# A change to a kernel

A Trainium2 kernel in Tile. Each change is traced through the code before it is run; then its result is given, and at the end why.

## The inputs

From the reference program:

~~~python
D_MODEL = 1024
BATCH = 1
SEQ = 256
DEPTH = 2
GRID_W = 64
CTX_LEN = 256
N_MIXERS = 4
Q_BLOCK = 128
ROPE_BASE = 10000.0
EPS = 1e-6
ADA_CHUNKS = 6
RET_HEADS = 4
RET_DK = D_MODEL // RET_HEADS
RET_DV = 2 * RET_DK
RET_CHUNK = 128
DIFF_HEADS = 8
DIFF_DH = D_MODEL // (2 * DIFF_HEADS)
DIFF_DV = 2 * DIFF_DH
NA_HEADS = 16
NA_DH = D_MODEL // NA_HEADS
NA_WIN_H = 8
NA_WIN_W = 16
MLA_HEADS = 16
MLA_Q_RANK = 256
MLA_KV_RANK = 128
MLA_NOPE = 64
MLA_ROPE = 32
MLA_V = 64
MLA_QK = MLA_NOPE + MLA_ROPE
FFN_HIDDEN = -(-8 * D_MODEL // (3 * 256)) * 256
HEAD_DIM = 64
ROT_DIM = HEAD_DIM // 4
ROPE_THETA = 500000.0
A_Q_HEADS = 8
A_KV_HEADS = 2
A_WINDOW = 128
B_GROUPS = ((128, 1), (512, 4), (2048, 16))
N_B_GROUPS = 3
B_HEADS_PER_GROUP = 4
D_FF = 4 * D_MODEL
PLE_DIM = 256
N_BRANCHES = 2
LN_EPS = 1e-5
DEEPNORM_ALPHA = (2 * DEPTH) ** 0.25
DEEPNORM_BETA = (8 * DEPTH) ** -0.25
A_Q_W = A_Q_HEADS * HEAD_DIM
A_KV_W = A_KV_HEADS * HEAD_DIM
B_W = B_HEADS * HEAD_DIM
def setup_inputs(seed=0):
    out = dict(first_inputs(seed))
    for name, value in second_inputs(seed + 1).items():
        if name != "x":
            out[name + "_2"] = value
    return out
def setup_inputs(seed=0):
    import zlib
    import numpy as np
    out = dict(_drawn_inputs(seed))
    spreads = {}
    factors = {'ret_norm_g': 8.0,
     'diff_q_norm_g': 8.0,
     'diff_k_norm_g': 8.0,
     'diff_lambda': 8.0,
     'diff_subln_g': 28.014,
     'b_gate_2': 8.0,
     'a_sink_2': 59.026,
     'w_branch_a_2': 3.319,
     'w_branch_b_2': 4.367,
     'b_ple_gate_2': 5.841}
    for name, (base, spread) in spreads.items():
        noise = np.random.default_rng([zlib.crc32(name.encode()), seed]).standard_normal(out[name].shape)
        drawn = base * np.exp(spread * noise) if base else spread * noise
        out[name] = __import__('jax').numpy.asarray(drawn.astype(out[name].dtype))
    for name, factor in factors.items():
        out[name] = (out[name] * factor).astype(out[name].dtype)
    return out
~~~

## The kernel

This version passes the check below. Parts that the changes do not touch are left out, as marked.

~~~python
import math
from contextlib import ExitStack
import concourse.bass as bass
import concourse.tile as tile
from concourse import bass_isa, mybir
from concourse._compat import with_exitstack
F32 = mybir.dt.float32
F32R = mybir.dt.float32r
BF16 = mybir.dt.bfloat16
AF = mybir.ActivationFunctionType
OP = mybir.AluOpType
AX = mybir.AxisListType
PSUM = bass.MemoryType.PSUM
D = 1024
RMS_EPS = 1e-6
LN_EPS = 1e-5
ALPHA = 4.0 ** 0.25
FFN = 2816
DFF = 4096
LAMBDA_INIT = 0.8 - 0.6 * math.exp(-0.3)
class Act:
    def __init__(self, hi, lo):
        self.hi, self.lo = hi, lo
@with_exitstack
def tile_blocks(ctx: ExitStack, tc: tile.TileContext, a, out, stop=None):
    nc = tc.nc
    pe, act, dve, pool = nc.tensor, nc.scalar, nc.vector, nc.gpsimd
    wp = ctx.enter_context(tc.tile_pool(name="weights", bufs=1))
    st = ctx.enter_context(tc.tile_pool(name="state", bufs=1))
    tp = ctx.enter_context(tc.tile_pool(name="temps", bufs=1))
    dr = ctx.enter_context(tc.tile_pool(name="dram", bufs=1, space=bass.MemoryType.DRAM))
    pp = ctx.enter_context(tc.tile_pool(name="psum", bufs=4, space=PSUM))
    SIZES = {"C0": 1024, "C1": 512, "P8": 2048, "P4": 1024, "D4": 1024, "G0": 1024, "G1": 1024}
# ... lines 34 to 37 left out
    def slot(tag, dt=F32R):
        return st.tile([128, SIZES[tag]], dt, tag=tag, name=tag)
    def t2(dt=F32):
        return tp.tile([128, 512], dt, tag="t2", name="t2", bufs=4)
    def tiny(n):
        if n > 8:
            return tp.tile([128, 16], F32, tag="tw", name="tw", bufs=2)[:, 0:n]
        return tp.tile([128, 8], F32, tag="ti", name="ti", bufs=20)[:, 0:n]
    def acc(rows=128, cols=512):
        return pp.tile([128, 512], F32, tag="acc", name="acc")[:rows, :cols]
    def sc(rows=128, cols=512):
        return pp.tile([128, 512], F32, tag="sc", name="sc", bufs=2)[:rows, :cols]
    def tr(cols=512):
        return pp.tile([128, 512], F32, tag="tr", name="tr", bufs=2)[:, :cols]
    def ta():
        return tp.tile([128, 512], F32, tag="ta", name="ta", bufs=4)
    def f(ap):
        return ap.bitcast(F32)
    def mm3(ps, lh, ll, rh, rl, start, stop):
        pe.matmul(ps, lh, rl, start=start, stop=False)
        pe.matmul(ps, lh, rh, start=False, stop=False)
        pe.matmul(ps, ll, rh, start=False, stop=stop)
    mhalf = st.tile([128, 8], F32, name="mhalf")
    pool.memset(mhalf, -0.5)
    act.activation(tiny(8), mhalf, AF.Tanh)
    cst = st.tile([128, 192], F32, name="cst")
    act.dma_start(cst, a["cst"])
    vec = st.tile([128, 224], F32, name="vec")
    nc.sync.dma_start(vec, a["vec"])
    row = st.tile([128, 280], F32, name="row")
    ident = cst[:, 0:128]
# ... lines 69 to 71 left out
    adab = vec[:, 16:112].rearrange("p (l c k) -> p l c k", l=2, c=6)
# ... lines 73 to 75 left out
    decay, qg, kg = row[:, 0:8], row[:, 8:72], row[:, 72:136]
    subg, sink = row[:, 136:264], row[:, 264:280]
# ... lines 78 to 85 left out
    def warm(n):
        z = slot("P4", F32)
        dve.memset(z[:, 0:512], 0.0)
        p = pp.tile([128, 512], F32, tag="acc", name="acc")
        for i in range(n):
            pe.matmul(p, z[:, 0:128], z[:, 0:512], start=True, stop=True)
    warm(5)
    def rsqrt(src, n, scale, eps):
        v = tiny(8)[:, :n]
        dve.tensor_scalar(v, src, scale, eps, op0=OP.mult, op1=OP.add)
        r = tiny(8)[:, :n]
        pool.tensor_tensor(r, v, mhalf[:, :n], op=OP.pow)
        return r
    def split(src, hi, lo):
        act.activation(hi, src, AF.Copy)
        dve.tensor_sub(lo, src, f(hi))
    def raw_units(src, kc, n):
        step = 1024 // n
        for k0 in range(0, kc, step):
            kk = min(step, kc - k0)
            r = wp.tile([128, 1024], F32, tag="raw", name="raw", bufs=3)[:, :kk * n]
            piece = src[:, k0:k0 + kk]
            if len(piece.shape) == 4:
                rv = r.rearrange("p (k s n) -> p k s n", k=kk, s=piece.shape[2])
                for i in range(piece.shape[2]):
                    nc.sync.dma_start(rv[:, :, i], piece[:, :, i])
            else:
                nc.sync.dma_start(r.rearrange("p (k n) -> p k n", n=n), piece)
            yield k0, kk, r
    bg, pace = [], [0.0, 120]
    def background(name, rate, jobs):
        bg.extend((name, rate, j) for j in jobs)
    def step():
        while bg:
            try:
                with tc.high_priority(offset=-pace[1]):
                    next(bg[0][2])
                return
            except StopIteration:
                bg.pop(0)
    def require(name):
        while any(b[0] == name for b in bg):
            step()
    def split_unit(r, n):
        h = wp.tile([128, 1024], F32R, tag="wh", name="wh", bufs=4)[:, :n]
        l = wp.tile([128, 1024], F32R, tag="wl", name="wl", bufs=4)[:, :n]
        split(r, h, l)
        return h, l
    def units(src, kc, n):
        for k0, kk, r in raw_units(src, kc, n):
            pace[0] = pace[0] + bg[0][1] if bg else 0.0
            while pace[0] >= 1:
                pace[0] -= 1
                step()
            h, l = split_unit(r, kk * n)
            hv, lv = h.rearrange("p (k n) -> p k n", n=n), l.rearrange("p (k n) -> p k n", n=n)
            yield k0, kk, hv, lv
    def rows_view(w):
        return w.rearrange("(k p) n -> p k n", p=128)
    def proj_tok(src, kc, tiles, n=512, t_outer=0):
        ps = [acc(cols=n) for _ in tiles]
        held = []
        for k0, kk, h, l in units(src, kc, n):
# ... lines 149 to 160 left out
    def run(g):
        r = None
        for r in g:
            pass
        return r
    def proj_feat(src, kc, n, x, t0, t1):
        ps = [acc(cols=t1 - t0) for _ in range(n // 128)]
        for k0, kk, h, l in units(src, kc, n):
            for i, p in enumerate(ps):
                for k in range(kk):
                    kg_ = k0 + k
                    w = slice(i * 128, (i + 1) * 128)
                    xh, xl = x.hi(kg_, t0, t1), x.lo(kg_, t0, t1)
                    mm3(p, h[:, k, w], l[:, k, w], xh, xl, kg_ == 0, kg_ == kc - 1)
        return ps
# ... lines 176 to 189 left out
    def ln_stats(xt):
        bs = tiny(12).rearrange("p (a b) -> p a b", a=2)
        for hf in range(2):
            dve.bn_stats(bs[:, hf], xt[:, hf * 512:(hf + 1) * 512])
        mv = tiny(2)
        dve.bn_aggr(mv, bs)
        return mv[:, 0:1], rsqrt(mv[:, 1:2], 1, 1.0, LN_EPS)
    def ln_rows(xt):
        mean, r = ln_stats(xt)
        nb = tiny(1)
        dve.scalar_tensor_tensor(nb, mean, -1.0, r, op0=OP.mult, op1=OP.mult)
        x0, x1 = xt[:, 0:512], xt[:, 512:1024]
        act.activation(x1, x1, AF.Identity, scale=r, bias=nb)
        dve.tensor_scalar(x0, x0, mean, r, op0=OP.subtract, op1=OP.mult)
        return [x0, x1]
    def turn(xn, c):
        ps = tr()
        for i in range(2):
            for t in range(2):
                o = ((c + i) % 4) * 128
                pe.transpose(ps[:, i * 256 + t * 128:i * 256 + t * 128 + 128], xn[t][(c + i) // 4][:, o:o + 128], ident)
        return ps.rearrange("p (c t) -> p c t", c=2)
    def affine(src, c, hi, lo, sc, sh):
        v = t2().rearrange("p (c t) -> p c t", c=2)
        act.activation(v[:, 0], src[:, 0], AF.Identity, scale=sc(c), bias=sh(c))
        dve.tensor_scalar(v[:, 1], src[:, 1], sc(c + 1), sh(c + 1), op0=OP.mult, op1=OP.add)
        split(v, hi, lo)
# ... lines 217 to 230 left out
    def proj_last(src, kc, tiles, epi, feat):
        ps = [[acc(), acc()] for _ in tiles] if len(tiles) == 2 else None
        assert ps or kc == 4
        def cols(k0, k1, n):
            return units(src[:, k0:k1, n * 512:(n + 1) * 512], k1 - k0, 512)
# ... lines 236 to 241 left out
        held = [list(cols(kc - 4, kc, n)) for n in range(2)]
        for t, (x, t0) in enumerate(tiles):
# ... lines 244 to 251 left out
            epi(t, p)
    def act256(hi, lo):
        hv, lv = hi.rearrange("p (c t) -> p c t", t=256), lo.rearrange("p (c t) -> p c t", t=256)
        x = Act(lambda k, a_, b_: hv[:, k, a_:b_], lambda k, a_, b_: lv[:, k, a_:b_])
        x.hv, x.lv = hv, lv
        x.quad = lambda k, col, hi: (hv if hi else lv)[:, k:k + 4, col:col + 128]
        return x
    def to_feat(s, hi, lo):
        pt = tr()
        for i in range(4):
            pe.transpose(pt[:, i * 128:(i + 1) * 128], s[:, i * 128:(i + 1) * 128], ident)
        split(pt.rearrange("p (c t) -> p c t", c=4), hi, lo)
    mods = [st.tile([128, 6, 8, 2], F32, name=f"mods{l}") for l in range(2)]
    tc_ = tiny(16)
    act.activation(tc_, cT, AF.Tanh, scale=0.5)
    sT = st.tile([128, 16], F32, name="sT")
    dve.scalar_tensor_tensor(sT, tc_, 1.0, cT, op0=OP.add, op1=OP.mult)
    dve.tensor_scalar(sT, sT, 0.5, None, op0=OP.mult)
    sTv = sT.rearrange("p (k s) -> p k s", s=2)
    sTh, sTl = [st.tile([128, 16], F32R, name=n_) for n_ in ("sTh", "sTl")]
    split(sT, sTh, sTl)
    sThv, sTlv = [t.rearrange("p (k s) -> p k s", s=2) for t in (sTh, sTl)]
    def ada_load(q):
        w = []
        for c in range(2):
            t = slot((("A2", "A3"), ("A4", "A5"), ("A6", "P8"), ("A2", "A3"))[q][c], F32).rearrange("p (k n) -> p k n", k=8)
            for k in (0, 4):
                nc.sync.dma_start(t[:, k:k + 4], rows_view(a["ada_w"][0])[:, k:k + 4, c * D + q * 256:c * D + q * 256 + 256])
            w.append(t)
        return w
    def ada_first(q, w):
        for c in range(2):
            ps = sc(rows=2, cols=256)
            for k0 in (0, 4):
                h, l = split_unit(w[c][:, k0:k0 + 4].rearrange("p k n -> p (k n)"), 1024)
                hv, lv = [t.rearrange("p (k n) -> p k n", n=256) for t in (h, l)]
                for k in range(4):
                    mm3(ps, sThv[:, k0 + k], sTlv[:, k0 + k], hv[:, k], lv[:, k], k0 + k == 0, k0 + k == 7)
            s = t2()[0:2, 0:256]
            act.activation(s, ps, AF.Copy)
            pt = tr(cols=4).rearrange("p (k s) -> p k s", s=2)
            for k in range(2):
                pe.transpose(pt[:, k], s[:, k * 128:(k + 1) * 128], ident[0:2, 0:2])
            dve.scalar_tensor_tensor(mods[0][:, c, q * 2:q * 2 + 2], pt, float(c),
                                     adab[:, 0, c, q * 2:q * 2 + 2].unsqueeze(2).to_broadcast([128, 2, 2]),
                                     op0=OP.add, op1=OP.add)
    def ada_cols(l, c, n, streams, gates=None, scratch=None):
        ac = [tp.tile([128, 256], F32, tag="ad", name="ad", bufs=2) for _ in streams]
        lo = c * D + n * 256
        if gates:
            for s in streams:
                nc.sync.dma_start(gates[s][:, n * 256:(n + 1) * 256], a["ada_b"][l, lo:lo + 256].partition_broadcast(128))
        for k0 in range(0, 8, 2):
            r = wp.tile([128, 512], F32, tag="rb", name="rb", bufs=2)
            rv = r.rearrange("p (k n) -> p k n", n=256)
            nc.sync.dma_start(rv, rows_view(a["ada_w"][l])[:, k0:k0 + 2, lo:lo + 256])
            for k in range(2):
                for s in streams:
                    w = sTv[:, k0 + k, s:s + 1]
                    if k0 + k == 0:
                        dve.tensor_scalar(ac[s], rv[:, k], w, None, op0=OP.mult)
                    else:
                        dve.scalar_tensor_tensor(ac[s], rv[:, k], w, ac[s], op0=OP.mult, op1=OP.add)
            yield
        for s in streams:
            rt = tp.tile([128, 256], F32, tag="ar", name="ar", bufs=1)
            pool.partition_all_reduce(rt, ac[s], 128, bass_isa.ReduceOp.add)
            if scratch is not None:
                nc.sync.dma_start(scratch[:, n * 256:(n + 1) * 256], rt[0:1])
                continue
            if gates:
                g = gates[s][:, n * 256:(n + 1) * 256]
                dve.tensor_add(g, g, rt)
                continue
            rv = rt.rearrange("p (k n) -> p k n", n=128)
            dve.tensor_tensor(rv, rv, ident.unsqueeze(1).to_broadcast([128, 2, 128]), op=OP.mult)
            m = tp.tile([128, 2], F32, tag="tb", name="tb", bufs=2)
            dve.tensor_reduce(m, rv, AX.X, OP.add)
            dve.scalar_tensor_tensor(mods[l][:, c, n * 2:n * 2 + 2, s], m, 1.0 if c in (1, 4) else 0.0,
                                     adab[:, l, c, n * 2:n * 2 + 2], op0=OP.add, op1=OP.add)
    def mod_fns(l, c, s):
        return (lambda k: mods[l][:, c + 1, k, s:s + 1]), (lambda k: mods[l][:, c, k, s:s + 1])
    def modulator(l, c, xs, acts):
        norm = {}
        def epi(t):
            norm[t] = rms_rows(xs[t])
        def feat(t):
            x, col, s = acts(t)
            feat_tile(norm[t], col, x, *mod_fns(l, c, s))
        return epi, feat
    def gated(xt, ps, gate, n):
        cs = slice(n * 512, (n + 1) * 512)
        t = t2()
        dve.tensor_tensor(t, ps, gate[:, cs], op=OP.mult)
        dve.tensor_add(xt[:, cs], xt[:, cs], t)
    ropeR_c = cb0[:, 0:512].rearrange("p (t d) -> p t d", t=2)
    ropeR_s = cb0[:, 512:1024].rearrange("p (t d) -> p t d", t=2)
    def act512(hh, hl):
        hv, lv = [[t.rearrange("p (c t) -> p c t", t=512) for t in ts] for ts in (hh, hl)]
        x = Act(lambda k, p, q: hv[k // 4][:, k % 4, p:q], lambda k, p, q: lv[k // 4][:, k % 4, p:q])
        x.pair = lambda k, col, hi: (hv if hi else lv)[k // 4][:, k % 4:k % 4 + 2, col:col + 256]
        x.quad = lambda k, col, hi: (hv if hi else lv)[k // 4][:, 0:4, col:col + 128]
        return x
# ... lines 355 to 384 left out
    log_gamma = st.tile([128, 8], F32, name="log_gamma")
    dve.tensor_scalar(log_gamma, decay, 0.0, None, op0=OP.min)
    dve.scalar_tensor_tensor(log_gamma, lg_p, -2.0, log_gamma, op0=OP.mult, op1=OP.add)
    ret_gh = st.tile([128, 16], F32, name="ret_gh")
    dve.tensor_scalar(ret_gh, ret_g, 0.5, None, op0=OP.mult)
    lg256, lg_neg = [st.tile([128, 8], F32, name=n_) for n_ in ("lg256", "lg_neg")]
    dve.tensor_scalar(lg256, log_gamma, 256.0, None, op0=OP.mult)
    dve.tensor_scalar(lg_neg, log_gamma, -1.0, None, op0=OP.mult)
    def mod_first(q):
        for s in range(2):
            sc, sh = mod_fns(0, 0, s)
            for k in (2 * q,):
                affine(xT[s][:, k:k + 2], k, h0.pair(k, s * 256, True), h0.pair(k, s * 256, False), sc, sh)
# ... lines 398 to 401 left out
    def ret_qk_src(h):
        return wqk[:, :, :, h * 256:(h + 1) * 256]
    def ret_decay(h):
        dt = slot("D4", F32).rearrange("p (j i) -> p j i", j=2)
        lf, lb = log_gamma[:, h:h + 1], log_gamma[:, 4 + h:5 + h]
        v2 = lambda t: t.rearrange("p (j i) -> p j i", j=2)
        u, v = t2(), t2()
        act.activation(u, cb1, AF.Exp, scale=lf, bias=lg256[:, h:h + 1])
        act.activation(v, cb1, AF.Exp, scale=lg_neg[:, 4 + h:5 + h], bias=lg256[:, 4 + h:5 + h])
        dve.tensor_tensor(dt[:, :, 0:256], v2(u), v2(v), op=OP.add)
        u, v = t2(), t2()
        dve.tensor_scalar(u, cb1, 0.0, lf, op0=OP.max, op1=OP.mult)
        dve.tensor_scalar(v, cb1, 0.0, lg_neg[:, 4 + h:5 + h], op0=OP.min, op1=OP.mult)
        dve.tensor_add(u, u, v)
        act.activation(dt[:, :, 256:512], v2(u), AF.Exp)
        for j in range(2):
            dg = dt[:, j, 256 + j * 128:384 + j * 128]
            dve.tensor_add(dg, dg, ident)
        return dt
# ... lines 421 to 439 left out
    def ret_in(h, g=None):
        qk, qkl = slot("A0"), slot("A1")
        qkv, qklv = [t.rearrange("p (c t) -> p c t", t=512) for t in (qk, qkl)]
        ret_qk(g or proj_tok(ret_qk_src(h), 8, tok4), qkv, qklv)
        vh, vl = [slot(t).rearrange("p (t d) -> p t d", t=4) for t in ("A2", "A3")]
        ps = run(proj_tok(wr[:, :, 2048 + h * 512:2560 + h * 512], 8, tok4))
        for t in range(4):
            split(ps[t], vh[:, t], vl[:, t])
        return qkv, qklv, vh, vl
# ... lines 449 to 463 left out
    def ret_gate(h):
        sg = slot("A6", F32).rearrange("p (c t) -> p c t", c=4)
        ps = proj_feat(wr[:, :, 4096 + h * 512:4608 + h * 512], 8, 512, h0, 0, 512)
        for c in range(4):
            th = t2()
            act.activation(th, ps[c], AF.Tanh, scale=0.5)
            dve.scalar_tensor_tensor(th, th, 1.0, ps[c], op0=OP.add, op1=OP.mult)
            act.activation(sg[:, c], th, AF.Copy, scale=ret_gh[:, h * 4 + c:h * 4 + c + 1])
        return sg
    def ret_av(loc, cro, vh, vl, sg, place):
# ... lines 474 to 505 left out
        return Act(lambda k, p, q: zv[:, k, p:q], lambda k, p, q: zlv[:, k, p:q])
    def ret_out(h, z, gates):
        xs = x_lat + x_ctx
        for n in range(2):
            src = wro[:, h * 4:h * 4 + 4, n * 512:(n + 1) * 512]
            ps = run(proj_tok(src, 4, [(z, t * 128) for t in range(4)]))
            for t in range(4):
                gated(xs[t], ps[t], gates[t // 2], n)
    first = proj_tok(ret_qk_src(0), 8, tok4)
    ada_first(0, w_first[0])
    for q in range(4):
# ... lines 517 to 520 left out
        mod_first(q)
        next(first)
        if q == 1:
            nc.sync.dma_start(cb1, a["ret_cst"][:, 0:512])
            nc.sync.dma_start(cb0, a["ret_cst"][:, 512:1536])
    gates = [slot("G0", F32), slot("G1", F32)]
    background("gate", 1, [ada_cols(0, 2, n, (0, 1), gates) for n in range(4)])
    background("ffn", 0.8, [ada_cols(0, c, n, (0, 1)) for c in (3, 4) for n in range(4)])
    pend = None
    for h in range(4):
        dt = ret_decay(h)
        qk, qkl, vh, vl = ret_in(h, first if h == 0 else None)
        loc, cro = ret_scores(qk, qkl, dt)
        if pend:
            require("gate")
        if pend and h < 3:
            ret_out(h - 1, pend, gates)
        sg = ret_gate(h)
        z = ret_av(loc, cro, vh, vl, sg, ("A0", "A1") if h == 3 else ("A4", "A5"))
        if h == 3:
            ret_out(2, pend, gates)
        pend = z
    require("ffn")
    x_all = x_lat + x_ctx
    h1 = act512([slot("H0"), slot("H1")], [slot("H2"), slot("H3")])
    epi, feat = modulator(0, 3, x_all, lambda t: (h1, t, t // 2))
    def gated_all(xs, gates, epi):
        def f_(t, ps):
            for n in range(2):
                gated(xs[t], ps[n], gates[t // 2], n)
            epi(t)
        return f_
    proj_last(wro[:, 12:16], 4, [(pend, t * 128) for t in range(4)], gated_all(x_all, gates, epi), feat)
    feat(3)
    def done(name, xs):
        if stop != name:
            return False
        for t, x in enumerate(xs):
            nc.sync.dma_start(out[t * 128:(t + 1) * 128], x)
        return True
    if done("ret", x_all):
        return
    def swiglu(l, x, ntok, cols, places, xs, gates, first_split, ends):
        w1, w2 = rows_view(a["ffn_w_in"][l]), rows_view(a["ffn_w_out"][l])
        per = 2048 // ntok
        nt = ntok // 128
        for part, (c0, c1) in enumerate(cols):
            hid = [None] * (c1 - c0)
            for c in range(c0, c1, 2):
                spans = [(0, ntok)]
                if first_split and c < 2 * first_split:
                    spans = [(0, ntok // 2), (ntok // 2, ntok)]
                if (c - c0) % per == 0:
                    th, tl = [slot(p).rearrange("p (c t) -> p c t", t=ntok) for p in places[(c - c0) // per]]
                held = [[(k0, kk, h, lo) for k0, kk, h, lo in units(w1[:, :, o + c * 128:o + c * 128 + 256], 8, 256)]
                        for o in (0, FFN)]
                for s in range(2):
                    i = (c - c0) % per + s
                    hid[c - c0 + s] = (th, tl, i)
                for p, q in spans:
                    ps = [[acc(cols=q - p) for _ in range(2)] for _ in range(2)]
                    for g in range(2):
                        for k0, kk, h, lo in held[g]:
                            for s in range(2):
                                w = slice(s * 128, s * 128 + 128)
                                for k in range(kk):
                                    mm3(ps[g][s], h[:, k, w], lo[:, k, w], x.hi(k0 + k, p, q), x.lo(k0 + k, p, q),
                                        k0 + k == 0, k0 + k == 7)
                    for s in range(2):
                        i = (c - c0) % per + s
                        u = t2()[:, 0:q - p]
                        act.activation(u, ps[0][s], AF.Tanh, scale=0.5)
                        dve.scalar_tensor_tensor(u, u, 1.0, ps[0][s], op0=OP.add, op1=OP.mult)
                        dve.scalar_tensor_tensor(u, u, 0.5, ps[1][s], op0=OP.mult, op1=OP.mult)
                        split(u, th[:, i, p:q], tl[:, i, p:q])
            require("gate")
            hx = Act(lambda k, p, q, hid=hid: hid[k][0][:, hid[k][2], p:q], lambda k, p, q, hid=hid: hid[k][1][:, hid[k][2], p:q])
            tiles = [(hx, t * 128) for t in range(nt)]
            last = part == len(cols) - 1
            if not last or nt > 2:
                c1_ = c1 - 4 if last else c1
                for n in range(2):
                    ps = run(proj_tok(w2[:, c0:c1_, n * 512:(n + 1) * 512], c1_ - c0, tiles))
                    for t in range(nt):
                        gated(xs[t], ps[t], gates[t // 2], n)
            if last:
                if nt > 2:
                    k_ = c1 - c0 - 4
                    hx = Act(lambda k, p, q, hx=hx: hx.hi(k + k_, p, q), lambda k, p, q, hx=hx: hx.lo(k + k_, p, q))
                    tiles, c0 = [(hx, t * 128) for t in range(nt)], c1 - 4
                epi, feat = ends()
                proj_last(w2[:, c0:c1], c1 - c0, tiles, gated_all(xs, gates, epi), feat)
                return feat
    gates = [slot("G0", F32), slot("G1", F32)]
    scratch = dr.tile([1, D], F32, name="gate_row")
    background("gate", 1, [ada_cols(0, 5, n, (0, 1), gates) for n in range(4)])
    background("mods", 1.3, [ada_cols(1, c, n, (0, 1)) for c in (0, 1) for n in range(4)])
    background("mods", 1.3, [ada_cols(1, 2, n, (0,), scratch=scratch) for n in range(4)])
    background("mods", 1.3, [ada_cols(1, c, n, (0,)) for c in (3, 4) for n in range(4)])
    hl1, hc1 = [None] * 2
    def l1_in():
        nonlocal hl1, hc1
        require("mods")
        hl1, hc1 = act256(slot("H0"), slot("H1")), act256(slot("H2"), slot("H3"))
        return modulator(1, 0, x_all, lambda t: ((hl1, hc1)[t // 2], t % 2, t // 2))
    feat = swiglu(0, h1, 512, [(0, 12), (12, 22)], [("A0", "A1"), ("A2", "A3"), ("A4", "A5")], x_all, gates, 1, l1_in)
    if done("L0", x_all):
        return
    lamv = tp.tile([128, 256], F32, tag="ad", name="ad", bufs=2)[:, 0:256]
    pool.dma_start(lamv, a["lam"].partition_broadcast(128))
    ropeD = tp.tile([128, 256], F32, tag="ar", name="ar", bufs=1)[:, 0:256]
    pool.dma_start(ropeD, a["diff_cst"])
    ropeD_c, ropeD_s = [ropeD[:, i * 128:(i + 1) * 128].rearrange("p (t d) -> p t d", t=2) for i in range(2)]
    prod = tp.tile([128, 256], F32, tag="ad", name="ad", bufs=2)[:, 0:128].rearrange("p (a d) -> p a d", a=2)
    lv = lamv.rearrange("p (a b d) -> p a b d", a=2, b=2)
    dve.tensor_tensor(prod, lv[:, :, 0], lv[:, :, 1], op=OP.mult)
    lsum = tiny(2)
    dve.tensor_reduce(lsum, prod, AX.X, OP.add)
    lexp = tiny(2)
    act.activation(lexp, lsum, AF.Exp)
    nlam = st.tile([128, 1], F32, name="nlam")
    dve.tensor_sub(nlam, lexp[:, 1:2], lexp[:, 0:1])
    dve.tensor_scalar(nlam, nlam, -LAMBDA_INIT, None, op0=OP.add)
    dve.tensor_scalar(subg, subg, 1.0 - LAMBDA_INIT, None, op0=OP.mult)
    def gain_tables(g, scale, tabs):
        gs = tp.tile([128, 256], F32, tag="ad", name="ad", bufs=2)[:, 0:64]
        dve.tensor_scalar(gs, g, scale, None, op0=OP.mult)
        dve.tensor_tensor(tabs[:, 0], ropeD_c, gs.unsqueeze(1).to_broadcast([128, 2, 64]), op=OP.mult)
        v = tabs[:, 1].rearrange("p t (r q d) -> p t r q d", r=2, q=2)
        c = ropeD_s.rearrange("p t (r q d) -> p t r q d", r=2, q=2)
        g4 = gs.rearrange("p (r q d) -> p r q d", r=2, q=2)
        for t in range(2):
            for q in range(2):
                dve.tensor_tensor(v[:, t, :, q], c[:, t, :, q], g4[:, :, 1 - q], op=OP.mult)
        return tabs
    tabs = slot("C1", F32).rearrange("p (i s t d) -> p i s t d", i=2, s=2, t=2)
    qtab = gain_tables(qg, 0.125, tabs[:, 0])
    ktab = gain_tables(kg, 1.0, tabs[:, 1])
    feat(3)
    wd = rows_view(a["diff_w_in"][0])
    tok2 = [(hl1, 0), (hl1, 128)]
    tokd = tok2 + [(hc1, 0), (hc1, 128)]
    def head_norm(ps, tab, t):
        u, v = t2(), t2()
        g3 = lambda x: x.rearrange("p (h d) -> p h d", h=8)
        act.activation(u, ps, AF.Square)
        ss = tiny(8)
        dve.tensor_reduce(ss, g3(u), AX.X, OP.add)
        r = rsqrt(ss, 8, 1.0 / 64, RMS_EPS)
        dve.tensor_tensor(g3(v), g3(ps), r.unsqueeze(2).to_broadcast([128, 8, 64]), op=OP.mult)
        if t is None:
            dve.tensor_tensor(g3(u), g3(v), kg.unsqueeze(1).to_broadcast([128, 8, 64]), op=OP.mult)
            return u
        w = t2()
        v5, w5 = [x.rearrange("p (h r q d) -> p h r q d", h=8, r=2, q=2) for x in (v, w)]
        s5 = tab[:, 1, t].rearrange("p (r q d) -> p r q d", r=2, q=2)
# ... lines 677 to 683 left out
    gates = [slot("G0", F32)]
# ... lines 685 to 691 left out
    def diff_q(n):
        for ps in proj_tok(wd[:, :, n * 512:(n + 1) * 512], 8, tok2):
            yield
        for t in range(2):
            tk = slice(t * 128, (t + 1) * 128)
            to_feat(head_norm(ps[t], qtab, t), qh[:, n * 4:n * 4 + 4, tk], ql[:, n * 4:n * 4 + 4, tk])
# ... lines 698 to 780 left out
    def weave(main, other, every=1):
        r, i = None, 0
        for r in main:
            i += 1
            if i % every == 0:
                next(other, None)
        return r
    run(diff_q(0))
# ... lines 789 to 792 left out
    kv1 = weave(diff_kv(1, ("A6", "P8"), ("A2", "A3")), att)
    run(att)
    o1 = [slot(t)[:, 0:1024].rearrange("p (h t) -> p h t", h=4) for t in ("H2", "H3")]
    att = diff_attend(1, kv1, *o1)
    od = Act(lambda k, p, q: (o0, o1)[k // 4][0][:, k % 4, p:q], lambda k, p, q: (o0, o1)[k // 4][1][:, k % 4, p:q])
    wdo = rows_view(a["diff_w_out"][0])
    epi, feat = modulator(1, 3, x_lat, lambda t: (h2, t, 0))
    epi = gated_all(x_lat, gates, epi)
    def diff_out():
        ps = [[acc() for _ in range(2)] for _ in range(2)]
        for half in range(2):
            held = []
            for n in range(2):
                for k0, kk, h, l in units(wdo[:, half * 4:half * 4 + 4, n * 512:(n + 1) * 512], 4, 512):
                    yield
                    held.append((n, half * 4 + k0, kk, h, l))
                    if not half:
                        for t in range(2):
                            out_mm(ps, t, held)
                        held = []
            if half:
                for t in range(2):
                    out_mm(ps, t, held)
                    if t:
                        feat(0)
                    epi(t, ps[t])
    def out_mm(ps, t, held):
        tk = (t * 128, t * 128 + 128)
        for n, k0, kk, h, l in held:
            for k in range(kk):
                mm3(ps[t][n], od.hi(k0 + k, *tk), od.lo(k0 + k, *tk), h[:, k], l[:, k], k0 + k == 0, k0 + k == 7)
    h2 = act256(slot("H0"), slot("H1"))
    g = diff_out()
    for i in range(9):
        next(att, None)
        if i % 2 == 0 and i < 8:
            next(g)
    run(att)
    run(g)
    feat(1)
    if done("diff", x_lat):
        return
    gates = [slot("G0", F32)]
    background("gate", 0.5, [ada_cols(1, 5, n, (0,), gates) for n in range(4)])
    hm = None
    def l2_in():
        nonlocal hm
        hm = act256(slot("H2"), slot("H3"))
        return (lambda t: None), (lambda t: feat_tile([x_lat[t][:, 0:512], x_lat[t][:, 512:1024]], t, hm))
    feat = swiglu(1, h2, 256, [(0, 22)], [("A0", "A3"), ("A1", "A4"), ("A2", "A5")], x_lat, gates, 0, l2_in)
    feat(1)
    if done("L1", x_lat):
        return
    m0, m1 = slot("C0", F32), slot("C1", F32)
    pool.dma_start(m0, a["masks"][:, 0:1024])
    pool.dma_start(m1, a["masks"][:, 1024:1536])
    mask_a = m0[:, 0:512].rearrange("p (t k) -> p t k", t=2)
    mask_b = [m0[:, 512:1024].rearrange("p (t k) -> p t k", t=2),
              m1[:, 0:256].unsqueeze(1).to_broadcast([128, 2, 256]),
              m1[:, 256:512].unsqueeze(1).to_broadcast([128, 2, 256])]
    gbh = st.tile([128, 2, 16], F32, name="gbh")
    dve.tensor_scalar(gbh, gate_b, 0.5, None, op0=OP.mult)
    xs = x_lat
    def gain(l, i):
        g, b = slot("X2", F32), slot("X3", F32)
        names = (("ln1_g_2", "ln1_b_2"), ("ln2_g_2", "ln2_b_2"))[i // 2]
        pool.dma_start(g, a[names[0]][l].partition_broadcast(128))
        pool.dma_start(b, a[names[1]][l].partition_broadcast(128))
        return g, b
    def post_norm(l, i, late=-150):
        g, b = gain(l, i)
        with tc.high_priority(offset=late):
            for t in range(2):
                dve.tensor_tensor(xs[t], xs[t], g, op=OP.mult)
                dve.tensor_add(xs[t], xs[t], b)
    for l in range(2):
# ... lines 869 to 875 left out
        for t in va_t + vb_t:
            pool.memset(f(t), 0.0)
        def va(kt, hl, kvh, odd):
            o = hl * 320 + kvh * 128 + (0 if odd else 64)
            return va_t[kt][:, o:o + 128]
        def vb_place(pair, arr):
            if pair < 4:
                return vb_t[pair // 2], arr * 384 + (pair % 2) * 192
            if pair == 4:
                return vb_t[2], arr * 192
            return vb_t[arr // 2], 1536 + (arr % 2) * 192
        def vb(kt, hl, head):
            t, o = vb_place(head // 2, kt * 2 + hl)
            o += (head % 2) * 64
            return t[:, o:o + 128]
        def rope(s, c0, nh, t):
            x = s[:, c0:c0 + nh * 64].rearrange("p (h d) -> p h d", d=64)
            uv = tp.tile([128, 256], F32, tag="ad", name="ad", bufs=2)
            u, v = [uv[:, i * 128:i * 128 + nh * 16].rearrange("p (h d) -> p h d", d=16) for i in range(2)]
            dve.tensor_tensor(u, x[:, :, 0:16], rope2_c[:, t].unsqueeze(1).to_broadcast([128, nh, 16]), op=OP.mult)
            for q in range(2):
                dve.tensor_tensor(v[:, :, q * 8:q * 8 + 8], x[:, :, 8 - q * 8:16 - q * 8],
                                   rope2_s[:, t, q * 8:q * 8 + 8].unsqueeze(1).to_broadcast([128, nh, 8]), op=OP.mult)
            dve.tensor_add(x[:, :, 0:16], u, v)
        def pairs_to_feat(srcs, npairs, dst, p0):
            for p in range(0, npairs, 2):
                m = min(2, npairs - p)
                ps = tr(cols=m * 256)
                for i in range(m):
                    for t in range(2):
                        pe.transpose(ps[:, i * 256 + t * 128:i * 256 + t * 128 + 128],
                                     srcs[t][:, (p + i) * 128:(p + i + 1) * 128], ident)
                split(ps.rearrange("p (c t) -> p c t", c=m), dst[0][:, p0 + p:p0 + p + m], dst[1][:, p0 + p:p0 + p + m])
        def v_split(ps, views):
            for src, hi, lo in views:
                split(src, hi, lo)
        def qkv(nb):
            for ps in proj_tok(wi[:, :, nb * 512:(nb + 1) * 512], 8, tokm):
# ... lines 914 to 965 left out
        def scores(q, k, base, qp, kp, mask, mx):
            s = ta().rearrange("p (t k) -> p t k", t=2)
            pr = slice(base, base + 64)
            for t in range(2):
                ps = sc(cols=256)
                tk = slice(t * 128, t * 128 + 128)
                mm3(ps, q[0][pr, qp, tk], q[1][pr, qp, tk], k[0][pr, kp], k[1][pr, kp], True, True)
                dve.tensor_tensor_reduce(out=s[:, t], in0=ps, in1=mask[:, t], scale=1.0, scalar=-3e38, op0=OP.add,
                                         op1=OP.max, accum_out=mx[:, t:t + 1])
            return s
        def probs_to_feat(s, hi, lo):
            ps = tr()
            for k in range(2):
                for t in range(2):
                    pe.transpose(ps[:, k * 256 + t * 128:k * 256 + t * 128 + 128], s[:, t, k * 128:k * 128 + 128], ident)
            split(ps, hi, lo)
# ... lines 982 to 985 left out
        def place():
            i = probs[0]
            probs[0] += 1
            if i % 2 == 0:
                probs[1] = slot(("H0", "H1")[(i // 2) % 2]).rearrange("p (u l n) -> p u l n", u=2, l=2)
            return probs[1][:, i % 2]
        def weigh(s, r, ps, v, first, last):
            dve.tensor_scalar(s[:, 0], s[:, 0], r[:, 0:1], None, op0=OP.mult)
            act.activation(s[:, 1], s[:, 1], AF.Copy, scale=r[:, 1:2])
            pt = place()
            probs_to_feat(s, pt[:, 0], pt[:, 1])
            for kt in range(2):
                ks = slice(kt * 256, kt * 256 + 256)
                mm3(ps, v(kt, 0), v(kt, 1), pt[:, 0, ks], pt[:, 1, ks], first and kt == 0, last and kt == 1)
        def attend_a():
            out = [None]
            def start(h):
                mx = tiny(2)
                return h, scores(qka, qka, (h % 2) * 64, h // 2, 4 + h // 4, mask_a, mx), mx
# ... lines 1005 to 1031 left out
            def start(n, g, mx):
                head = 4 * g + n
                return scores(qb, kb, (head % 2) * 64, head // 2, head // 2, mask_b[g], mx[:, g])
            def soft(ss, mx):
                nm = tiny(2)
                dve.tensor_reduce(nm, mx.rearrange("p g t -> p t g"), AX.X, OP.max, negate=True)
                sm = tiny(6).rearrange("p (g t) -> p g t", g=3)
                for g in range(3):
                    for t in range(2):
                        act.activation(ss[g][:, t], ss[g][:, t], AF.Exp, bias=nm[:, t:t + 1], accum_out=sm[:, g, t:t + 1])
                sd = tiny(2)
                dve.tensor_reduce(sd, sm.rearrange("p g t -> p t g"), AX.X, OP.add)
                r = tiny(2)
                dve.reciprocal(r, sd)
                return r
# ... lines 1047 to 1106 left out
        def epi(t, ps):
            for n in range(2):
                x = xs[t][:, n * 512:(n + 1) * 512]
                dve.scalar_tensor_tensor(x, x, ALPHA, ps[n], op0=OP.mult, op1=OP.add)
            rows[t] = ln_rows(xs[t])
        def feat(t):
            feat_tile(rows[t], t, hp, lambda c: lnv[:, l, 0, c:c + 1], lambda c: lnv[:, l, 1, c:c + 1])
# ... lines 1114 to 1176 left out
        def feat(t):
            if l == 0:
                feat_tile(rows[t], t, hm, lambda c: lnv[:, 0, 2, c:c + 1], lambda c: lnv[:, 0, 3, c:c + 1])
# ... lines 1180 to 1195 left out
    def feat(v):
        return v.reshape(-1, v.shape[-1] // 128, 128).transpose(2, 0, 1)
# ... lines 1198 to 1205 left out
    def rope2d(d):
        half, qt = d // 2, d // 4
        inv = np.power(f32(10000.0), -np.arange(qt, dtype=f32) / f32(qt)).astype(f32)
        cs, sn = [], []
        for p in (pos // 64, pos % 64):
            ang = (p.astype(f32)[:, None] * inv[None, :]).astype(f32).astype(np.float64)
            cs += [np.cos(ang), np.cos(ang)]
            sn += [-np.sin(ang), np.sin(ang)]
        return [tiles(np.concatenate(v, axis=1).astype(f32)) for v in (cs, sn)]
    def tiles(m):
        return m.reshape(2, 128, -1).transpose(1, 0, 2).reshape(128, -1)
# ... lines 1217 to 1230 left out
_OUTS = [((1, 256, 1024), 'float32')]
def kernel(**inputs):
# ... lines 1233 to 1239 left out
    for name, arr in _layouts(inputs).items():
        arrays[f"in_{name}_dram"] = arr
        aps[name] = nc.dram_tensor(f"in_{name}_dram", arr.shape, _mybir.dt.from_np(arr.dtype), kind="ExternalInput").ap()
    out = nc.dram_tensor("out_0_dram", (256, 1024), _mybir.dt.float32, kind="ExternalOutput").ap()
# ... lines 1244 to 1248 left out
~~~

## The check

Each version is built for the chip and then run in the instruction-level simulator with its race detector on. The run must end, and the outputs must be finite and agree with the reference within bounds. A version can fail by a data race, a semaphore race, a deadlock, NaN or inf, wrong values, a read of memory that it has not written, or a refusal by the build. The simulator fills memory that was never written with NaN and refuses most reads of bytes that still belong to an earlier tile. Tile gives a tile its slot at its first write; tiles of one tag take their slots in the order in which the code first writes them, while other ready work may be reordered; a deadlock over slots is found when the kernel is built.

## Change 1, to the kernel above

~~~diff
--- before.py
+++ after.py
@@ -112,14 +112,13 @@
             else:
                 nc.sync.dma_start(r.rearrange("p (k n) -> p k n", n=n), piece)
             yield k0, kk, r
-    bg, pace = [], [0.0, 120]
+    bg, pace = [], [0.0]
     def background(name, rate, jobs):
         bg.extend((name, rate, j) for j in jobs)
     def step():
         while bg:
             try:
-                with tc.high_priority(offset=-pace[1]):
-                    next(bg[0][2])
+                next(bg[0][2])
                 return
             except StopIteration:
                 bg.pop(0)
@@ -296,39 +295,38 @@
                                      adab[:, 0, c, q * 2:q * 2 + 2].unsqueeze(2).to_broadcast([128, 2, 2]),
                                      op0=OP.add, op1=OP.add)
     def ada_cols(l, c, n, streams, gates=None, scratch=None):
-        ac = [tp.tile([128, 256], F32, tag="ad", name="ad", bufs=2) for _ in streams]
-        lo = c * D + n * 256
+        ac = [tp.tile([128, 512], F32, tag="ad", name="ad", bufs=2) for _ in streams]
+        lo, cs = c * D + n * 512, slice(n * 512, (n + 1) * 512)
         if gates:
             for s in streams:
-                nc.sync.dma_start(gates[s][:, n * 256:(n + 1) * 256], a["ada_b"][l, lo:lo + 256].partition_broadcast(128))
-        for k0 in range(0, 8, 2):
+                nc.sync.dma_start(gates[s][:, cs], a["ada_b"][l, lo:lo + 512].partition_broadcast(128))
+        for k in range(8):
             r = wp.tile([128, 512], F32, tag="rb", name="rb", bufs=2)
-            rv = r.rearrange("p (k n) -> p k n", n=256)
-            nc.sync.dma_start(rv, rows_view(a["ada_w"][l])[:, k0:k0 + 2, lo:lo + 256])
-            for k in range(2):
-                for s in streams:
-                    w = sTv[:, k0 + k, s:s + 1]
-                    if k0 + k == 0:
-                        dve.tensor_scalar(ac[s], rv[:, k], w, None, op0=OP.mult)
-                    else:
-                        dve.scalar_tensor_tensor(ac[s], rv[:, k], w, ac[s], op0=OP.mult, op1=OP.add)
+            nc.sync.dma_start(r, a["ada_w"][l, k * 128:(k + 1) * 128, lo:lo + 512])
+            for s in streams:
+                w = sTv[:, k, s:s + 1]
+                if k == 0:
+                    dve.tensor_scalar(ac[s], r, w, None, op0=OP.mult)
+                else:
+                    dve.scalar_tensor_tensor(ac[s], r, w, ac[s], op0=OP.mult, op1=OP.add)
             yield
         for s in streams:
-            rt = tp.tile([128, 256], F32, tag="ar", name="ar", bufs=1)
-            pool.partition_all_reduce(rt, ac[s], 128, bass_isa.ReduceOp.add)
-            if scratch is not None:
-                nc.sync.dma_start(scratch[:, n * 256:(n + 1) * 256], rt[0:1])
-                continue
-            if gates:
-                g = gates[s][:, n * 256:(n + 1) * 256]
-                dve.tensor_add(g, g, rt)
-                continue
-            rv = rt.rearrange("p (k n) -> p k n", n=128)
-            dve.tensor_tensor(rv, rv, ident.unsqueeze(1).to_broadcast([128, 2, 128]), op=OP.mult)
-            m = tp.tile([128, 2], F32, tag="tb", name="tb", bufs=2)
-            dve.tensor_reduce(m, rv, AX.X, OP.add)
-            dve.scalar_tensor_tensor(mods[l][:, c, n * 2:n * 2 + 2, s], m, 1.0 if c in (1, 4) else 0.0,
-                                     adab[:, l, c, n * 2:n * 2 + 2], op0=OP.add, op1=OP.add)
+            for h in range(2):
+                cs = slice(n * 512 + h * 256, n * 512 + h * 256 + 256)
+                rt = tp.tile([128, 256], F32, tag="ar", name="ar", bufs=1)
+                pool.partition_all_reduce(rt, ac[s][:, h * 256:h * 256 + 256], 128, bass_isa.ReduceOp.add)
+                if scratch is not None:
+                    nc.sync.dma_start(scratch[:, cs], rt[0:1])
+                elif gates:
+                    dve.tensor_add(gates[s][:, cs], gates[s][:, cs], rt)
+                else:
+                    rv = rt.rearrange("p (k n) -> p k n", n=128)
+                    dve.tensor_tensor(rv, rv, ident.unsqueeze(1).to_broadcast([128, 2, 128]), op=OP.mult)
+                    m = tp.tile([128, 2], F32, tag="tb", name="tb", bufs=2)
+                    dve.tensor_reduce(m, rv, AX.X, OP.add)
+                    j = n * 4 + h * 2
+                    dve.scalar_tensor_tensor(mods[l][:, c, j:j + 2, s], m, 1.0 if c in (1, 4) else 0.0,
+                                             adab[:, l, c, j:j + 2], op0=OP.add, op1=OP.add)
     def mod_fns(l, c, s):
         return (lambda k: mods[l][:, c + 1, k, s:s + 1]), (lambda k: mods[l][:, c, k, s:s + 1])
     def modulator(l, c, xs, acts):
@@ -524,8 +522,9 @@
             nc.sync.dma_start(cb1, a["ret_cst"][:, 0:512])
             nc.sync.dma_start(cb0, a["ret_cst"][:, 512:1536])
     gates = [slot("G0", F32), slot("G1", F32)]
-    background("gate", 1, [ada_cols(0, 2, n, (0, 1), gates) for n in range(4)])
-    background("ffn", 0.8, [ada_cols(0, c, n, (0, 1)) for c in (3, 4) for n in range(4)])
+    background("gate", 1, [ada_cols(0, 2, n, (0, 1), gates) for n in range(2)])
+    background("ffn", 1.2, [ada_cols(0, c, n, (0, 1)) for c in (3, 4) for n in range(2)])
+    background("mods", 1.2, [ada_cols(1, 0, n, (0, 1)) for n in range(2)])
     pend = None
     for h in range(4):
         dt = ret_decay(h)
@@ -613,10 +612,10 @@
                 return feat
     gates = [slot("G0", F32), slot("G1", F32)]
     scratch = dr.tile([1, D], F32, name="gate_row")
-    background("gate", 1, [ada_cols(0, 5, n, (0, 1), gates) for n in range(4)])
-    background("mods", 1.3, [ada_cols(1, c, n, (0, 1)) for c in (0, 1) for n in range(4)])
-    background("mods", 1.3, [ada_cols(1, 2, n, (0,), scratch=scratch) for n in range(4)])
-    background("mods", 1.3, [ada_cols(1, c, n, (0,)) for c in (3, 4) for n in range(4)])
+    background("gate", 1, [ada_cols(0, 5, n, (0, 1), gates) for n in range(2)])
+    background("mods", 1.1, [ada_cols(1, 1, n, (0, 1)) for n in range(2)])
+    background("mods", 1.1, [ada_cols(1, 2, n, (0,), scratch=scratch) for n in range(2)])
+    background("mods2", 1.1, [ada_cols(1, c, n, (0,)) for c in (3, 4) for n in range(2)])
     hl1, hc1 = [None] * 2
     def l1_in():
         nonlocal hl1, hc1
@@ -626,12 +625,12 @@
     feat = swiglu(0, h1, 512, [(0, 12), (12, 22)], [("A0", "A1"), ("A2", "A3"), ("A4", "A5")], x_all, gates, 1, l1_in)
     if done("L0", x_all):
         return
-    lamv = tp.tile([128, 256], F32, tag="ad", name="ad", bufs=2)[:, 0:256]
+    lamv = tp.tile([128, 512], F32, tag="ad", name="ad", bufs=2)[:, 0:256]
     pool.dma_start(lamv, a["lam"].partition_broadcast(128))
     ropeD = tp.tile([128, 256], F32, tag="ar", name="ar", bufs=1)[:, 0:256]
     pool.dma_start(ropeD, a["diff_cst"])
     ropeD_c, ropeD_s = [ropeD[:, i * 128:(i + 1) * 128].rearrange("p (t d) -> p t d", t=2) for i in range(2)]
-    prod = tp.tile([128, 256], F32, tag="ad", name="ad", bufs=2)[:, 0:128].rearrange("p (a d) -> p a d", a=2)
+    prod = tp.tile([128, 512], F32, tag="ad", name="ad", bufs=2)[:, 0:128].rearrange("p (a d) -> p a d", a=2)
     lv = lamv.rearrange("p (a b d) -> p a b d", a=2, b=2)
     dve.tensor_tensor(prod, lv[:, :, 0], lv[:, :, 1], op=OP.mult)
     lsum = tiny(2)
@@ -643,7 +642,7 @@
     dve.tensor_scalar(nlam, nlam, -LAMBDA_INIT, None, op0=OP.add)
     dve.tensor_scalar(subg, subg, 1.0 - LAMBDA_INIT, None, op0=OP.mult)
     def gain_tables(g, scale, tabs):
-        gs = tp.tile([128, 256], F32, tag="ad", name="ad", bufs=2)[:, 0:64]
+        gs = tp.tile([128, 512], F32, tag="ad", name="ad", bufs=2)[:, 0:64]
         dve.tensor_scalar(gs, g, scale, None, op0=OP.mult)
         dve.tensor_tensor(tabs[:, 0], ropeD_c, gs.unsqueeze(1).to_broadcast([128, 2, 64]), op=OP.mult)
         v = tabs[:, 1].rearrange("p t (r q d) -> p t r q d", r=2, q=2)
@@ -796,6 +795,7 @@
     att = diff_attend(1, kv1, *o1)
     od = Act(lambda k, p, q: (o0, o1)[k // 4][0][:, k % 4, p:q], lambda k, p, q: (o0, o1)[k // 4][1][:, k % 4, p:q])
     wdo = rows_view(a["diff_w_out"][0])
+    require("mods2")
     epi, feat = modulator(1, 3, x_lat, lambda t: (h2, t, 0))
     epi = gated_all(x_lat, gates, epi)
     def diff_out():
@@ -833,7 +833,7 @@
     if done("diff", x_lat):
         return
     gates = [slot("G0", F32)]
-    background("gate", 0.5, [ada_cols(1, 5, n, (0,), gates) for n in range(4)])
+    background("gate", 0.5, [ada_cols(1, 5, n, (0,), gates) for n in range(2)])
     hm = None
     def l2_in():
         nonlocal hm
@@ -890,7 +890,7 @@
             return t[:, o:o + 128]
         def rope(s, c0, nh, t):
             x = s[:, c0:c0 + nh * 64].rearrange("p (h d) -> p h d", d=64)
-            uv = tp.tile([128, 256], F32, tag="ad", name="ad", bufs=2)
+            uv = tp.tile([128, 512], F32, tag="ad", name="ad", bufs=2)[:, 0:256]
             u, v = [uv[:, i * 128:i * 128 + nh * 16].rearrange("p (h d) -> p h d", d=16) for i in range(2)]
             dve.tensor_tensor(u, x[:, :, 0:16], rope2_c[:, t].unsqueeze(1).to_broadcast([128, nh, 16]), op=OP.mult)
             for q in range(2):
~~~

### Trace

1. The diff, hunk by hunk.
 - `pace` loses its second entry, and `step()` calls `next(bg[0][2])` without the `tc.high_priority(offset=-pace[1])` wrapper.
 - `ada_cols` works on 512 columns. Tag `ad` (bufs=2) grows from 256 to 512 fp32. `r` (tag `rb`) holds one k row of 512, so there are eight yields per job. The epilogue loops over two halves, each with an `ar` tile (bufs=1).
 - First `background` set: job counts halve, "ffn" goes to 1.2, and `ada_cols(1, 0, ...)` moves here under the name "mods".
 - Second set: gate, c=1, c=2, and c=3,4 under a new name "mods2".
 - `lamv`, `prod`, `gs` and `uv` take the wider `ad` tile.
 - `require("mods2")` is added before `modulator(1, 3, ...)`.
 - The last gate job list is halved.

2. Are the indices of the new `ada_cols` right? With n in 0..1, `lo = c*1024 + n*512`. The row piece `a["ada_w"][l, k*128:(k+1)*128, lo:lo+512]` puts partition p on input row k*128+p, as the old `rows_view` did. The epilogue has h=0,1 and `j = n*4 + h*2`: n=0 gives j=0,2 and n=1 gives j=4,6, so all eight columns of `mods` are covered. The gate columns n*512+h*256 cover 0..1023. The ident mask over [128,2,128] is unchanged. The values are right.

3. Are the new operands legal? `partition_all_reduce` reads a 256-column slice of an SBUF tile and writes an SBUF tile; no PSUM is involved. `tensor_scalar` and `scalar_tensor_tensor` use `sTv[:, k, s:s+1]`, a [128,1] scalar, as before. Every partition range starts at 0. Legal. SBUF growth is two `ad` buffers times 1 KiB per partition; the whole total cannot be formed from the printed lines.

4. Is `mods` written before each read? `l1_in` reads c=0 and c=1 after `require("mods")`, and all jobs of that name precede "mods2" in the list. c=3,4 are read through `modulator(1, 3, ...)` after `require("mods2")`. The scratch jobs (c=2) are named "mods" and so are traced before `l1_in` returns. The order of naming holds.

5. What is the state of the job list when `swiglu` for layer 0 begins? In the first loop the gate jobs have 2*8 yields, "ffn" 4*8 and "mods" 2*8, 64 in all. `step()` on StopIteration pops and continues `while bg`, so the call that runs one job's epilogue also runs the next job's k=0. Emptying the list takes 65 calls.
 Unit counts follow from `step = 1024 // n`: a 512-wide kc=8 projection has 4 units, and a kc=4 one has 2. Head 0 has about 8 units after the list is made (`first` is mostly consumed; `proj_tok` is partly left out). Heads 1 to 3 have 4+4+4+4=16 each. The first 16 units give 16 calls, `require("gate")` gives call 17, and the remaining 40 units at 1.2 give about 48 calls, so about 65. The `proj_last` on `wro[:, 12:16]` adds 4 more units. The list is empty, or within a step or two of it, at the second `background`.

6. Where does the list stand at the end of layer 0's `swiglu`? Jobs: gate 16 yields, "mods" 4*8=32, "mods2" 4*8=32; 80 yields, 81 calls to empty it.
 Units before `ends()`: w1 has 11 column pairs, each with 2 halves of 2 units (n=256, step 4), so 44. w2 part 0 has kc=12: 6 units for each n, 12. Part 1 has kc=10-4=6: 3 units for each n, 6. That makes 62.
 The first 17 units at rate 1 give about 17 calls, and the other 45 at 1.1 give about 49: 66 calls. "mods" ends at call 49, so `require("mods")` does nothing. `proj_last` then runs `held = [list(cols(kc - 4, kc, n)) for n in range(2)]`, 4 units, about 4 calls. The count is near 70 of 81.
 Calls 65 to 72 are the k=0..7 yields of the third "mods2" job (c=4, n=0). Could the estimate be wrong enough to matter? An error of several calls still leaves the list nonempty. In a nonempty list that has been stepped, the head job always stands at a yield, after its k=0 write and before its epilogue, because the epilogue and the next k=0 share one call. Had "mods" been late, `require("mods")` itself would have started "mods2" at k=0. So one `ac` tile is open here.

7. What held here before the change? All later jobs bore the name "mods", so `require("mods")` in `l1_in` ran until `bg` was empty. No `ac` was open when `lamv` was written. The new name "mods2" takes that drain away and moves it to a `require` far below.

8. What does the open `ac` meet next? The code after `swiglu` uses the same tags:
 - `lamv`, tag `ad`, bufs=2: first written by `pool.dma_start(lamv, ...)`. Slots: `ac` has one, `lamv` the other.
 - `ropeD`, tag `ar`, bufs=1: first written by `pool.dma_start(ropeD, ...)`. It takes the only `ar` slot once the previous `rt` is released.
 - `prod`, tag `ad`: first written by `dve.tensor_tensor(prod, lv[:, :, 0], lv[:, :, 1], op=OP.mult)`, which reads `lamv`. `lamv` therefore cannot be released before `prod` is written, and `prod` can only have the slot of `ac`.

9. Can `ac` be released by reordering? Its remaining rows k and its epilogue are traced later, at the units of `diff_q` and onward. The multiply-adds on `ac` need only `rb` tiles and could run ahead. Its last reads are `pool.partition_all_reduce(rt, ac[s][:, h*256:h*256+256], ...)`, and `rt` is tag `ar`, bufs=1, first written in code after `ropeD`. So that write waits for the release of `ropeD`.
 `ropeD` is last read in `gain_tables`, by `dve.tensor_tensor(tabs[:, 0], ropeD_c, gs...)` and the `ropeD_s` products. These read `gs`, tag `ad`, which is first written after `prod`.

10. The chain closes: `prod` waits for `ac`; `ac` waits for `rt`; `rt` waits for `ropeD`; `ropeD` waits for the `gs` products; `gs` follows `prod` in its tag and waits for it. No reordering opens it, since each link is a slot or a data dependency. The priority wrapper does not matter to it.

11. Remaining places. `rope` takes `uv` in `ad` late, after the last gate jobs, whose `require("gate")` drains a list that holds nothing else. The `scratch` read is in left-out lines; its writers are traced before `l1_in` returns. `gates` for layer 0 is required inside `swiglu` before `gated`.

12. Weighing. The arithmetic and operands of the wider `ada_cols` close cleanly. The slot cycle between `ad` and `ar` around `lamv`, `ropeD`, `prod` and `gs` does not depend on the exact pace, only on "mods2" being unfinished there, which 81 calls needed against about 70 made supports. It should be found as a slot deadlock when the kernel is built. A space refusal is possible but unsupported by any sum. The forecast is a deadlock.

Verdict before the run: it deadlocks (chance of passing: 5 in 100).

### Result

The version deadlocked.

~~~text
DeadlockException: Deadlock detected!
Tile ad_7245 (needed by I-7246, InstTensorTensor from kernel.py::635) is waiting for a slot of tag 'ad' (without tag= or offset=, a tile's tag is its name) of pool 'temps' (bufs=2); all of that tag's slots are held by ad_6876, ad_7241.
Tile ar_7332 (needed by I-7333, InstPartitionAllReduce from kernel.py::317) is waiting for a slot of tag 'ar' (without tag= or offset=, a tile's tag is its name) of pool 'temps' (bufs=1); all of that tag's slots are held by ar_7243.
Tile rb_7387 (needed by I-7388, InstDMACopy from kernel.py::305) is waiting for a slot of tag 'rb' (without tag= or offset=, a tile's tag is its name) of pool 'weights' (bufs=2); all of that tag's slots are held by rb_7345, rb_7366.
Tile G0_9233 (needed by I-9245, InstDMACopy from kernel.py::302) is waiting for a slot of tag 'G0' (without tag= or offset=, a tile's tag is its name) of pool 'state' (bufs=1); all of that tag's slots are held by G0_7294.
Tile acc_7458 (needed by I-7481, InstMatmult from kernel.py::57) is waiting for a slot of tag 'acc' (without tag= or offset=, a tile's tag is its name) of pool 'psum' (bufs=4); all of that tag's slots are held by acc_7304, acc_7305, acc_7456, acc_7457.
Tile wh_7685 (needed by I-7687, InstActivation from kernel.py::100) is waiting for a slot of tag 'wh' (without tag= or offset=, a tile's tag is its name) of pool 'weights' (bufs=4); all of that tag's slots are held by wh_7465, wh_7498, wh_7531, wh_7564.
Tile raw_7785 (needed by I-7786, InstDMACopy from kernel.py::113) is waiting for a slot of tag 'raw' (without tag= or offset=, a tile's tag is its name) of pool 'weights' (bufs=3); all of that tag's slots are held by raw_7680, raw_7713, raw_7755.
If the tiles on a line above must be live at the same time, raise bufs= for their tag or give some of them another tag.
  line 1244, in kernel: with _tile.TileContext(nc, schedule_with_timeline_sim=True) as tc:
~~~

## Trying a fix

Steps 8 to 10 found it: `prod` is ad_7245, behind open `ac` ad_6876 and `lamv` ad_7241; the `rt` ar_7332 waits for `ropeD` ar_7243. This repair keeps "mods2" deferred: the four table temporaries leave `ad` and `ar` for existing `t2` slots.

~~~diff
--- before.py
+++ after.py
@@ -626,10 +626,10 @@
     if done("L0", x_all):
         return
-    lamv = tp.tile([128, 512], F32, tag="ad", name="ad", bufs=2)[:, 0:256]
+    lamv = t2()[:, 0:256]
     pool.dma_start(lamv, a["lam"].partition_broadcast(128))
-    ropeD = tp.tile([128, 256], F32, tag="ar", name="ar", bufs=1)[:, 0:256]
+    ropeD = t2()[:, 0:256]
     pool.dma_start(ropeD, a["diff_cst"])
     ropeD_c, ropeD_s = [ropeD[:, i * 128:(i + 1) * 128].rearrange("p (t d) -> p t d", t=2) for i in range(2)]
-    prod = tp.tile([128, 512], F32, tag="ad", name="ad", bufs=2)[:, 0:128].rearrange("p (a d) -> p a d", a=2)
+    prod = t2()[:, 0:128].rearrange("p (a d) -> p a d", a=2)
     lv = lamv.rearrange("p (a b d) -> p a b d", a=2, b=2)
     dve.tensor_tensor(prod, lv[:, :, 0], lv[:, :, 1], op=OP.mult)
@@ -643,5 +643,5 @@
     dve.tensor_scalar(subg, subg, 1.0 - LAMBDA_INIT, None, op0=OP.mult)
     def gain_tables(g, scale, tabs):
-        gs = tp.tile([128, 512], F32, tag="ad", name="ad", bufs=2)[:, 0:64]
+        gs = t2()[:, 0:64]
         dve.tensor_scalar(gs, g, scale, None, op0=OP.mult)
         dve.tensor_tensor(tabs[:, 0], ropeD_c, gs.unsqueeze(1).to_broadcast([128, 2, 64]), op=OP.mult)
~~~

The tables no longer wait for `ac` or `rt`. In `t2`, `lamv`, `ropeD`, `prod` and the first `gs` fill four slots; the second `gs` takes that of `lamv`, which `prod` frees. No space is added. A left-out later reader of `ropeD`, or a left-out user of `ad` or `ar` before `require("mods2")`, could bring another cycle, and the wider `ad` has had no full run. These risks look small. Chance of passing: 86 in 100.

The patched version passed the check.

The pass confirms that moving `lamv`, `ropeD`, `prod` and `gs` to `t2` opens the cycle, and that the wider `ad` fits and computes within the bounds; the patched version was not run on a chip. The patch cures the fault for the check. "mods2" stays deferred, and no tile is added. It gives up `t2` slots while the tables are built, so later `t2` users may wait. The four changed lines were tested only together.

## Why change 1 failed

The deciding rule comes from the section on the check and from the message: tiles of one tag get slots in code order, and a slot stays held until its tile's last access. In the passing kernel every later job bore the name "mods", so `require("mods")` in `l1_in` emptied `bg` before `lamv`. No job was open across the table code, and sharing `ad` and `ar` with it was safe.

On a chip. The build stops while the instructions are being ordered, so no program exists and nothing reaches a chip.

The trace in hindsight. Steps 7 to 10 decided it and hold: the lost drain, and the closed chain of slots. The pass of the patched version, which takes the table code off both tags and leaves the jobs alone, bears them out.

Recounted: 16+32+32 = 80 yields, 81 calls; 44+12+6 = 62 units; 17 + 49 = 66 calls, and about 70 after four more units at 1.1. Step 5 leaned on left-out `proj_tok` for `first`, step 6 partly on `proj_last`; the held `ac` confirms an open job, not the exact call. The pass also settles the space doubt of step 3: the wider `ad` has room.

To carry over. When a change renames or splits background jobs that are drained by name, recheck each later use of the pool tags that those jobs hold across their yields, as `ac` holds `ad`, or have still to take before they can finish, as `rt` takes `ar`. List which tiles can still be open there, and follow each tag's slots in code order for a cycle.
